# A change to a kernel

A Trainium2 kernel in raw Bass. Each change is traced through the code before it is run; then its result is given, and at the end why.

## The inputs

From the reference program:

~~~python
D_MODEL = 1024
BATCH = 1
SEQ = 512
DEPTH = 2
N_MIXERS = 4
D_FF = 2816
NORM_EPS = 1e-6
N_SUBLAYERS = 3
N_ADA = 3 * N_SUBLAYERS
POOL_WINDOWS = (2, 4, 8, 16)
POOL_GROUP = D_MODEL // len(POOL_WINDOWS)
POOL_MAX_W = max(POOL_WINDOWS)
FOX_HEADS = 16
FOX_HEAD_DIM = D_MODEL // FOX_HEADS
FOX_BLOCK = 128
S5_GROUP = 16
S5_GROUPS = D_MODEL // S5_GROUP
S5_STATE = 64
S5_DT_MIN = 1e-3
S5_DT_MAX = 1e-1
CONV_WIDTH = 3
LAYERS_PER_MIXER = tuple(len(range(m, DEPTH, N_MIXERS)) for m in range(N_MIXERS))
N_BRANCH = 4
BRANCH_WIDTH = 256
MLA_HEADS = 4
MLA_Q_LORA = 384
MLA_KV_LORA = 128
MLA_NOPE = 64
MLA_ROPE = 32
MLA_V = 64
FNET_GROUPS = 4
FNET_GROUP_DIM = 64
DIFF_HEADS = 4
DIFF_HEAD_DIM = 32
HGRN_HEADS = 4
HGRN_KEY_DIM = 64
HGRN_VAL_DIM = 64
HGRN_CHUNK = 64
D_FF_2 = -(-8 * D_MODEL // (3 * 256)) * 256
ROPE_THETA = 10000.0
Q_BLOCK = 128
EPS = 1e-6
IN_TOTAL = sum(IN_WIDTHS)
_drawn_inputs = setup_inputs
def setup_inputs(seed=0):
    out = dict(first_inputs(seed))
    for name, value in second_inputs(seed + 1).items():
        if name != "x":
            out[name + "_2"] = value
    return out
def setup_inputs(seed=0):
    import zlib
    import numpy as np
    out = dict(_drawn_inputs(seed))
    spreads = {}
    factors = {'norm_g': 3.896,
     'pool_scale': 3.194,
     'fox_q_gain': 8.0,
     'fox_k_gain': 8.0,
     'ln_mix_2': 3.004,
     'mla_g_qa_2': 8.0,
     'mla_g_kva_2': 8.0,
     'mla_g_qn_2': 8.0,
     'mla_g_kn_2': 8.0,
     'diff_g_qn_2': 8.0,
     'diff_g_kn_2': 8.0,
     'diff_g_sub_2': 33.15,
     'hgrn_g_on_2': 30.564,
     'ln_ffn_2': 4.047,
     'diff_lk2_2': 3.165}
    for name, (base, spread) in spreads.items():
        noise = np.random.default_rng([zlib.crc32(name.encode()), seed]).standard_normal(out[name].shape)
        drawn = base * np.exp(spread * noise) if base else spread * noise
        out[name] = jnp.asarray(drawn.astype(out[name].dtype))
    for name, factor in factors.items():
        out[name] = (out[name] * factor).astype(out[name].dtype)
    return out
~~~

## The kernel

This version passes the check below. Parts that the changes do not touch are left out, as marked.

~~~python
from contextlib import ExitStack
import numpy as np
import concourse.bass as bass
from concourse import mybir
F32 = mybir.dt.float32
F32R = mybir.dt.float32r
BF16 = mybir.dt.bfloat16
U8 = mybir.dt.uint8
ALU = mybir.AluOpType
ACT = mybir.ActivationFunctionType
AX = mybir.AxisListType
P = 128
S = 512
D = 1024
DC = D // P
FF = 2816
FC = FF // P
TB = S // P
LAYERS = 2
EPS = 1e-6
STAGES = 4
WORDS = 8 * P
DOWN_K = [(0, 8), (8, 8), (16, 6)]
# ... lines 24 to 29 left out
    col, at = {}, 0
# ... lines 31 to 34 left out
        col[name] = at
# ... lines 36 to 43 left out
        self.unit = 0
        self.pair = 0
        self.xchunk = 0
# ... lines 47 to 50 left out
        self.item = 0
        self.block = 0
        self.head = 0
        self.opair = 0
        self.qk = 0
        self.turn = 0
        self.split_o = 0
        self.part = 0
# ... lines 59 to 62 left out
def build(nc, A, out):
    ctx = ExitStack()
    with ctx:
        def sem(name):
            return ctx.enter_context(nc.semaphore(name))
# ... lines 68 to 76 left out
        def at(name, shape, dt, where, extra=0):
            return nc.alloc_sbuf_tensor_at(name, shape, dt, offset=base + off[where] + extra)
        CH = S * 4
# ... lines 80 to 89 left out
        h_hi = at("h_hi", [P, DC * S], F32R, "h")
        h_lo = at("h_lo", [P, DC * S], F32R, "h", DC * CH)
# ... lines 92 to 103 left out
        sq = at("sq", [P, 2 * S], F32, "pairs", 4 * CH)
# ... lines 105 to 114 left out
        ident, ones, blk64, blk32, rot32, rot96, mask = (
            consts[:, CONST[c]:CONST[c] + P] for c in ("ident", "ones", "blk64", "blk32", "rot32", "rot96", "mask"))
        dft = consts[:, CONST["dft"]:CONST["dft"] + 2 * P]
        negident_r = small("negident_r", 16, F32R)
        ident_bf = small("ident_bf", P, BF16)
        mask_bf = small("mask_bf", P, BF16)
# ... lines 121 to 125 left out
        nmax = small("nmax", 16)
        rsum = small("rsum", 16)
        rinv = small("rinv", 16)
# ... lines 129 to 133 left out
        eps = small("eps", 1)
        bank = [ctx.enter_context(nc.psum_tensor(f"bank{i}", [P, S], F32)) for i in range(8)]
        GATE, UP, Y, STAT, MODS = bank[0:2], bank[2:4], bank[4:6], bank[6], bank[7]
# ... lines 137 to 142 left out
        unit_done = sem("unit_done")
# ... lines 144 to 147 left out
        x_written = sem("x_written")
# ... lines 149 to 168 left out
        z_ready = sem("z_ready")
# ... lines 170 to 175 left out
        gln_ready = sem("gln_ready")
        grstd_ready = sem("grstd_ready")
        gnormed = sem("gnormed")
        score_ready = sem("score_ready")
        nmax_ready = sem("nmax_ready")
        exp_ready = sem("exp_ready")
        p_scaled = sem("p_scaled")
        turned = sem("turned")
        pt_ready = [sem("pt_ready_even"), sem("pt_ready_odd")]
        head_done = sem("head_done")
        qk_hi_ready = sem("qk_hi_ready")
# ... lines 187 to 192 stand in the diff
        cum_ready = sem("cum_ready")
        part_done = sem("part_done")
# ... lines 195 to 220 left out
        def chunk(t, i, n=1):
            if isinstance(i, int):
                return t[:, i * S:(i + n) * S]
            return t[:, bass.ds(i * S, n * S)]
# ... lines 225 to 236 left out
        def rbuf(i, rows):
            return chunk((sg, prod)[i % 4 // 2], i % 2)[0:rows]
        def wk(i, m=1):
            return work[:, i * S:(i + m) * S]
        def rk(i):
# ... lines 242 to 255 stand in the diff
            return rk((FOX_QH if kind == "q" else FOX_KH) + c % 2)
        def fox_low(kind, c):
            return rk(FOX_AT[kind] + c % 2)
        fox_cum_parts = rk(FOX_CUM + 1)
        fox_cum_high = [(wk(FOX_CUM)[0:16], fox_cum_parts[r:r + 16]) for r in (0, 64)]
        fox_cum_low = [(wk(FOX_CUM)[0:16], fox_cum_parts[0:16], fox_cum_parts[r + 32:r + 48]) for r in (0, 64)]
        o_hi = at("o_hi", [P, 8 * S], F32R, "work", 28 * CH)
        o_lo = at("o_lo", [P, 8 * S], F32R, "work", 36 * CH)
# ... lines 264 to 269 left out
        def ex(i, m=1):
            return extra[:, i * S:(i + m) * S]
# ... lines 272 to 303 left out
        def diff_attention():
            def rows(m):
# ... lines 306 to 318 left out
        LEVELS = [256, 128, 64, 32, 16, 8, 4, 2, 1, 0]
# ... lines 320 to 323 left out
        def h_scores(hp, c):
            return ex(c) if hp == 0 else (ex(4), ex(5), wk(26), wk(27))[c]
        def fox_head(h):
            r = slice((h % 2) * 64, (h % 2) * 64 + 64)
            c = h // 2
# ... lines 329 to 336 stand in the diff
                return A["ffn_w_in"][l, s], A["ffn_w_out"][l, s]
            return A["w_gate_up_2"][i - 4], A["w_down_2"][i - 4]
# ... lines 339 to 346 left out
        def _(sp):
# ... lines 348 to 357 left out
            def ada_load(m, v, back=0):
# ... lines 359 to 365 left out
                rows = A["ada_w"][n.vec // 9, k * P:(k + 1) * P]
# ... lines 367 to 483 left out
                def link(ins):
                    chain[0] += 1
                    ins.then_inc(win_ready, 1)
                    pool.wait_ge(win_ready, chain[0])
# ... lines 488 to 506 left out
        def _(act):
            n = Tally()
            def convert(rel, i=0, per=STAGES):
# ... lines 510 to 513 left out
                act.wait_ge(w_loaded[slot], 16 * (u // STAGES + 1) + 16 * (per // STAGES) * i)
                if not (isinstance(i, int) and i == 0 and u < 2):
                    act.wait_ge(unit_done, per * i + u - 1)
                nc.scalar.activation(w_hi[:, w * WORDS:(w + 1) * WORDS], stage[:, slot * WORDS:(slot + 1) * WORDS],
                                     ACT.Copy).then_inc(w_hi_ready, 1)
            def squares(d, i=0, per=0):
# ... lines 520 to 525 stand in the diff
                nc.scalar.activation(chunk(sq, d % 2), chunk(x, d + per * i), ACT.Square).then_inc(sq_ready, 1)
            def norm():
                act.wait_ge(stat_ready, n.norm + 1)
                nc.scalar.activation(rstd[:], STAT[:], ACT.Ln, scale=1.0 / D, bias=eps[:, 0:1]).then_inc(ln_ready, 1)
                act.wait_ge(ln_ready, n.norm + 1)
                nc.scalar.activation(rstd[:], rstd[:], ACT.Exp, scale=-0.5).then_inc(rstd_ready, 1)
                n.norm += 1
            def normed(shift):
                for k in range(DC):
                    e = (n.norm - 1) * DC + k
                    act.wait_ge(t_ready, e + 1)
                    nc.scalar.activation(chunk(h_hi, k), chunk(sg, k % 2), ACT.Identity,
                                         bias=shift[:, k:k + 1]).then_inc(h_hi_ready, 1)
            def ffn(i):
# ... lines 540 to 556 left out
                def step_out(j):
                    for c in range(12):
                        last = j == 1 and c == 11
# ... lines 560 to 648 left out
            def output_product(count=DC):
                for d in range(count - 1):
                    convert(d + 2)
                    squares(d)
                squares(count - 1)
                convert(count + 1)
                n.unit += count
                n.xchunk += DC
            def pool_mixer():
                act.dma_start(wk(POOL_R, 4).rearrange("p (g t) -> p g t", g=4), A["window_rc"].partition_broadcast(P)) \
                    .then_inc(rc_loaded, 16)
                for k in range(DC):
                    e = (n.norm - 1) * DC + k
                    act.wait_ge(t_ready, e + 1)
                    nc.scalar.activation(wk(POOL_H + k), chunk(sg, k % 2), ACT.Identity,
                                         bias=shift_of(1)[:, k:k + 1]).then_inc(h_hi_ready, 1)
# ... lines 665 to 675 left out
                n.unit += 4
                n.xchunk += DC
# ... lines 678 to 734 stand in the diff
                nc.scalar.activation(prod[0:16, 0:S], prod[0:16, 0:S], ACT.Exp).then_inc(gate_steps, 1)
                act.wait_ge(gate_steps, 2)
                nc.scalar.activation(prod[0:16, 0:S], prod[0:16, 0:S], ACT.Ln, bias=ones[0:16, 0:1]) \
# ... lines 738 to 776 stand in the diff
            def parts(dsts):
                for dst in dsts:
                    rows, cols = dst.shape
                    act.wait_ge(part_done, n.part + 1)
                    nc.scalar.activation(dst, bank[n.z % 4][0:rows, 0:cols], ACT.Copy).then_inc(z_ready, 1)
                    n.part += 1
                    n.z += 1
            def splits(srcs, oc):
                for c, src in enumerate(srcs):
                    nc.scalar.activation(chunk(o_hi, oc + c), src, ACT.Copy).then_inc(split_hi, 1)
# ... lines 787 to 832 left out
            def mix(l):
# ... lines 834 to 855 left out
                small_norms(diff_sub_norms)
                act.wait_ge(gnormed, n.item)
# ... lines 858 to 863 stand in the diff
                recurrence(0)
                recurrence(1)
# ... lines 866 to 868 left out
                def step(j):
                    for nn in range(2):
                        for c, (kind, d) in enumerate(MERGE_UNITS):
                            rel = nn * 10 + c
# ... lines 873 to 922 left out
        def _(dve):
            n = Tally()
            chain = [0]
            def link(ins):
                chain[0] += 1
                ins.then_inc(dve_chain, 1)
                dve.wait_ge(dve_chain, chain[0])
# ... lines 930 to 997 left out
            def residual(d, y, i=0, per=0):
                cd = coef[:, d + per * i:d + per * i + 1]
                nc.vector.scalar_tensor_tensor(chunk(x, d + per * i), y, cd, chunk(x, d + per * i),
                                               ALU.mult, ALU.add).then_inc(x_written, 1)
            def ffn(i, s):
# ... lines 1003 to 1035 left out
                for j in range(2):
                    for c in range(12):
                        last = j == 1 and c == 11
                        if not last:
                            convert(c + 2, j, 12)
                        if c % 3 == 2:
                            dve.wait_ge(unit_done, n.unit + 12 * j + c + 1)
                            residual(c // 3, Y[(c // 3) % 2][:], j, 4)
                        if last:
                            convert(c + 2, j, 12)
                n.unit += 3 * DC
            def converts(count):
# ... lines 1048 to 1060 stand in the diff
                q = n.square
                rows = it["rows"]
                if q >= 2:
                    dve.wait_ge(gsum_done, q - 1)
                nc.vector.tensor_tensor(chunk(sq, q % 2)[0:rows], it["srcs"][a][0:rows], it["srcs"][a][0:rows],
                                        ALU.mult).then_inc(gsq_ready, 1)
# ... lines 1067 to 1083 left out
                            ins = nc.vector.scalar_tensor_tensor(dst[0:it["rows"]], src[0:it["rows"]],
                                                                 gn[0:it["rows"]], r, ALU.mult, ALU.mult)
# ... lines 1086 to 1093 left out
            def attention(at_):
                heads, causal = at_["heads"], at_["causal"]
                mp = len(heads[0]["maps"])
                def width(b):
                    return (b + 1) * P if causal else S
                def maxima(h):
                    for a in range(mp):
                        for b in range(TB):
                            e = n.block + (h * mp + a) * TB + b
                            col = (h % 2) * 8 + a * 4 + b
                            dve.wait_ge(score_ready, e + 1)
                            nc.vector.tensor_reduce(nmax[:, col:col + 1], bank[b][:, 0:width(b)], AX.X, ALU.max,
                                                    negate=True).then_inc(nmax_ready, 1)
# ... lines 1107 to 1196 left out
                    link(nc.vector.tensor_tensor(t, bank[4 + n.rot % 2][0:r["rows"], :], r["sin"], ALU.mult))
# ... lines 1198 to 1376 left out
            def fox(s):
                def low_weights(kind, c):
                    convert(fox_unit[kind, c] + 2)
                def squared(kind, c):
                    q = 2 * c + (kind == "k")
                    dve.wait_ge(z_ready, fox_unit[kind, c] + 1)
                    if q >= 2:
                        dve.wait_ge(gsum_done, q - 1)
                    src = fox_raw(kind, c)
                    nc.vector.tensor_tensor(chunk(sq, q % 2), src, src, ALU.mult).then_inc(gsq_ready, 1)
                def normed(kind, c):
                    item = 2 * c + (kind == "k")
                    dve.wait_ge(grstd_ready, item + 1)
                    gn = sgain[:, 0:1] if kind == "q" else vec[:, VEC["fox_k"]:VEC["fox_k"] + 1]
                    nc.vector.scalar_tensor_tensor(fox_raw(kind, c), fox_raw(kind, c), gn, rbuf(item, P), ALU.mult,
                                                   ALU.mult).then_inc(gnormed, 1)
                def low(src, hi, lo):
                    dve.wait_ge(qk_hi_ready, n.qk + 1)
                    nc.vector.tensor_tensor(lo, src, hi.bitcast(F32), ALU.subtract).then_inc(qk_ready, 1)
# ... lines 1396 to 1429 stand in the diff
                dve.wait_ge(z_ready, 1)
                f, cum = wk(FOX_F)[0:16], wk(FOX_CUM)[0:16]
                link(nc.vector.tensor_scalar(f, f, vec[0:16, VEC["fox_b"]:VEC["fox_b"] + 1], None, ALU.add))
                link(nc.vector.tensor_scalar(prod[0:16, S:2 * S], f, -1.0, None, ALU.mult))
                nc.vector.tensor_tensor(prod[0:16, 0:S], f, prod[0:16, S:2 * S], ALU.min).then_inc(gate_steps, 1)
                low_weights("q", 0)
                squared("q", 0)
                dve.wait_ge(gate_steps, 3)
                link(nc.vector.scalar_tensor_tensor(f, f, 0.0, prod[0:16, 0:S], ALU.min, ALU.subtract))
# ... lines 1439 to 1488 stand in the diff
            link(nc.vector.tensor_copy(ident_bf[:], ident))
            link(nc.vector.tensor_copy(hmask[:], wk(40, 2)))
            link(nc.vector.memset(negident_r[:].bitcast(F32), 0.0))
            for r in (0, 32, 64, 96):
                link(nc.vector.tensor_scalar(negident_r[r:r + 16, :], ident[r:r + 16, r:r + 16], -1.0, None, ALU.mult))
            nc.vector.tensor_copy(mask_bf[:], mask).then_inc(consts_set, 1)
            logits = vec[:, VEC["lb"]:VEC["lb"] + 8].rearrange("p (a l c) -> p a l c", a=2, l=2)
            big = lbw[:, 0:4].rearrange("p (a c) -> p a c", a=2)
            first = lbw[:, 4:8].rearrange("p (a c) -> p a c", a=2)
# ... lines 1498 to 1539 left out
        def _(pe):
            n = Tally()
            def products(dst, rel, ks, hi, lo, first, last, i=0, per=STAGES, cols=P, col=0, more=False):
                u = n.unit + rel
                w = u % 2
                pe.wait_ge(w_lo_ready, per * i + u + 1)
                for a, k in enumerate(ks):
                    at_ = w * WORDS + a * cols + col
                    wh, wl = w_hi[:, at_:at_ + P], w_lo[:, at_:at_ + P]
                    nc.tensor.matmul(dst, wh, chunk(hi, k), start=first and a == 0, stop=False)
                    nc.tensor.matmul(dst, wh, chunk(lo, k), start=False, stop=False)
                    ins = nc.tensor.matmul(dst, wl, chunk(hi, k), start=False, stop=last and a == len(ks) - 1)
                if not more:
                    ins.then_inc(unit_done, 1)
# ... lines 1554 to 1678 left out
                    def turn(kc):
                        t = n.turn + 4 * h + kc
                        if t >= 2:
                            pe.wait_ge(pt_ready[t % 2], t // 2)
                        for b in range(kc if causal else 0, TB):
                            ins = nc.tensor.transpose(bank[4 + t % 2][:, b * P:(b + 1) * P],
                                                      at_["p"](h, 0)[:, b * S + kc * P:b * S + (kc + 1) * P], ident)
                        ins.then_inc(turned, 1)
                    def weigh(kc):
                        t = n.turn + 4 * h + kc
                        lo = kc * P if causal else 0
                        pe.wait_ge(pt_ready[t % 2], t // 2 + 1)
                        ins = nc.tensor.matmul(ob[rows:rows + 64, lo:S], heads[h]["v"][kc], at_["pt"](kc)[:, lo:S],
                                               start=kc == 0, stop=kc == TB - 1)
                        if kc == TB - 1:
                            ins.then_inc(head_done, 1)
# ... lines 1695 to 1710 left out
            def output_product(hi, lo, ready, count):
                for d in range(DC):
                    if d >= 2:
                        pe.wait_ge(x_written, n.xchunk + d - 1)
                    if d == 0:
                        for k in range(DC):
                            pe.wait_ge(ready, count + k + 1)
                            products(Y[0][:], 0, (k,), hi, lo, k == 0, k == DC - 1, col=k * P, more=k < DC - 1)
                    else:
                        products(Y[d % 2][:], d, range(DC), hi, lo, True, True)
                n.unit += DC
# ... lines 1722 to 1738 left out
                    nc.tensor.matmul(bank[4 + n.rot % 2][0:r["rows"], :], r["rot"], xc, start=True, stop=True) \
# ... lines 1740 to 1780 left out
            def mix(l):
# ... lines 1782 to 1844 left out
                def step(j):
                    for nn in range(2):
                        for c, (kind, d) in enumerate(MERGE_UNITS):
                            rel = nn * 10 + c
# ... lines 1849 to 1853 left out
                            else:
                                if isinstance(j, int) and j == 0 and rel == 1:
                                    pe.wait_ge(split_ready, n.split)
                                    pe.wait_ge(o_ready, n.opair)
                                if not (isinstance(j, int) and j == 0 and n.merge + nn * DC + d == 0):
                                    pe.wait_ge(gated_ready, 16 * j + n.merge + nn * DC + d)
                                for m in range(4):
                                    ks = (4 * j + 2 * nn, 4 * j + 2 * nn + 1)
                                    products(bank[4 + m][:], rel, ks, o_hi, o_lo, True, True, j, 20, cols=4 * P,
                                             col=m * P, more=m < 3)
                looped(pe, 2, step)
                n.unit += 40
# ... lines 1866 to 1974 stand in the diff
                if d >= 4:
                    pe.wait_ge(x_written, d - 3)
                for t in range(TB):
                    ins = nc.tensor.transpose(bank[d % 4][:, t * P:(t + 1) * P],
                                              xin[:, t * D + d * P:t * D + (d + 1) * P], ident)
# ... lines 1980 to 2015 left out
        for kind in ("ffn0", ("pool", "fox")[l], "ffn1"):
# ... lines 2017 to 2061 left out
    first = (i % 32) < 16
# ... lines 2063 to 2069 left out
    scale = (i[:, None] // 64 == i[None] // 64) / np.sqrt(64.0 * S)
# ... lines 2071 to 2086 left out
def kernel(**inputs):
# ... lines 2088 to 2094 left out
    A = {name: nc.dram_tensor(f"in_{name}", a.shape, mybir.dt.from_np(a.dtype), kind="ExternalInput").ap()
# ... lines 2096 to 2100 left out
~~~

## The check

Each version is built for the chip and then run in the instruction-level simulator with its race detector on. The run must end, and the outputs must be finite and agree with the reference within bounds. A version can fail by a data race, a semaphore race, a deadlock, NaN or inf, wrong values, a read of memory that it has not written, or a refusal by the build. The simulator fills memory that was never written with NaN and refuses most reads of bytes that still belong to an earlier tile.

## Change 1, to the kernel above

~~~diff
--- before.py
+++ after.py
@@ -187,6 +187,9 @@
         qk_ready = sem("qk_ready")
         o_hi_ready = sem("o_hi_ready")
         o_ready = sem("o_ready")
+        fox_turned = sem("fox_turned")
+        fox_pt_act = sem("fox_pt_act")
+        fox_pt_dve = sem("fox_pt_dve")
         gate_steps = sem("gate_steps")
         v_turned = sem("v_turned")
         v_ready = sem("v_ready")
@@ -242,14 +245,35 @@
             return work_r[:, i * S:(i + 1) * S]
         POOL_H, POOL_W, POOL_R, POOL_P = 0, 8, 24, 28
         POOL_Y = bank[4:6] + bank[0:4] + bank[6:8]
-        FOX_Q, FOX_QH, FOX_K, FOX_KH, FOX_V, FOX_P, FOX_T, FOX_F, FOX_CUM = 0, 2, 4, 6, 8, 10, 18, 22, 23
+        FOX_Q, FOX_QH, FOX_K, FOX_KH, FOX_V, FOX_P, FOX_F, FOX_CUM = 0, 2, 4, 6, 8, 10, 18, 19
         fox_order = [("f", 0), ("q", 0), ("k", 0), ("v", 0), ("q", 1)]
         for pair_ in range(DC - 1):
             fox_order += [("k", pair_ + 1), ("v", pair_ + 1)] + ([("q", pair_ + 2)] if pair_ + 2 < DC else [])
         fox_unit = {what: rel for rel, what in enumerate(fox_order)}
         FOX_AT = {"q": FOX_Q, "k": FOX_K, "v": FOX_V}
-        def fox_bank(rel):
-            return bank[6 + (rel % 2 if rel < 5 else 0)]
+        def fox_bank(kind, c):
+            return bank[3 if kind != "f" and c % 2 == (kind == "k") else 6]
+        FOX_PAIRS = [((1, 0), (3, 1)), ((2, 0), (2, 1)), ((3, 0), (1, 1)), ((0, 0), (0, 1))]
+        FOX_READS = [((3, 1), 2, 1), ((3, 0), 5, 2), ((1, 0), 6, 4), ((1, 1), 6, 4), ((2, 0), 7, 6), ((0, 0), 7, 6),
+                     ((2, 1), 8, 8), ((0, 1), 8, 8)]
+        def fox_scores(b, r):
+            if b == 3:
+                return bank[4 * r][:]
+            if b == 1:
+                return bank[2][:, r * 256:r * 256 + 256]
+            return bank[1 + 4 * r][:, 0:3 * P] if b == 2 else bank[1 + 4 * r][:, 3 * P:S]
+        def fox_turns(kc, r):
+            if kc == 0:
+                return bank[4 * r][:]
+            if kc == 2:
+                return bank[2][:, r * 256:r * 256 + 256]
+            return bank[1 + 4 * r][:, 0:3 * P] if kc == 1 else bank[1 + 4 * r][:, 3 * P:S]
+        def fox_pt(kc, r):
+            if kc == 2:
+                return ex(2)[:, r * 256:r * 256 + 256]
+            if kc == 0:
+                return ex(3 * r)
+            return ex(1 + 3 * r)[:, 0:3 * P] if kc == 1 else ex(1 + 3 * r)[:, 3 * P:S]
         def fox_raw(kind, c):
             return wk(FOX_AT[kind] + c % 2)
         def fox_high(kind, c):
@@ -329,8 +353,6 @@
             v = [fox_raw("v", c)[:, t * P + (h % 2) * 64:t * P + (h % 2) * 64 + 64] for t in range(TB)]
             return dict(q=(fox_high("q", c)[r], fox_low("q", c)[r]), k=(fox_high("k", c)[r], fox_low("k", c)[r]),
                         v=v, p=wk(FOX_P + 4 * (h % 2), 4))
-        def fox_pt(kc):
-            return wk(FOX_T + kc)
         def ffn_weights(i):
             if i < 4:
                 l, s = i // 2, i % 2
@@ -520,6 +542,8 @@
                 if n.norm == N_NORMS:
                     return
                 e = n.xchunk + d
+                if d + per * i == DC - 1:
+                    nc.scalar.preload_act_table_set("natural_log_exp_and_others")
                 act.wait_ge(x_written, per * i + e + 1)
                 if d + per * i >= 2:
                     act.wait_ge(ss_added, (DC - 1) * (n.xchunk // DC) + d + per * i - 1)
@@ -678,57 +702,55 @@
             def fox():
                 def evict(kind, c):
                     rel = fox_unit[kind, c]
+                    act.wait_ge(unit_done, n.unit + rel + 1)
+                    if kind != "f" and c >= 2:
+                        if kind == "v":
+                            act.wait_ge(head_done, 2 * c - 2)
+                        else:
+                            act.wait_ge(score_ready, 8 * (c - 1))
+                    rows = 16 if kind == "f" else P
+                    dst = wk(FOX_F) if kind == "f" else fox_raw(kind, c)
+                    nc.scalar.activation(dst[0:rows], fox_bank(kind, c)[0:rows, :], ACT.Copy).then_inc(z_ready, 1)
                     convert(rel + 2)
-                    act.wait_ge(unit_done, n.unit + rel + 1)
-                    if kind == "f":
-                        nc.scalar.activation(wk(FOX_F)[0:16], fox_bank(rel)[0:16, :], ACT.Copy).then_inc(z_ready, 1)
-                        return
-                    if kind == "q" and c >= 2:
-                        act.wait_ge(score_ready, TB * (2 * c - 2))
-                    if kind == "k" and c >= 2:
-                        act.wait_ge(score_ready, TB * (2 * c - 2))
-                    if kind == "v" and c >= 2:
-                        act.wait_ge(head_done, 2 * c - 2)
-                    nc.scalar.activation(fox_raw(kind, c), fox_bank(rel)[:], ACT.Copy).then_inc(z_ready, 1)
                 def inverse_root(kind, c):
                     item = 2 * c + (kind == "k")
                     act.wait_ge(gsum_done, item + 1)
                     if item >= 4:
                         act.wait_ge(gnormed, item - 3)
                     r = rbuf(item, P)
-                    nc.scalar.activation(r, bank[3][:], ACT.Ln, scale=1.0 / 64, bias=eps[:, 0:1]).then_inc(gln_ready, 1)
+                    nc.scalar.activation(r, fox_bank(kind, c)[:], ACT.Ln, scale=1.0 / 64, bias=eps[:, 0:1]) \
+                        .then_inc(gln_ready, 1)
                     act.wait_ge(gln_ready, item + 1)
                     nc.scalar.activation(r, r, ACT.Exp, scale=-0.5).then_inc(grstd_ready, 1)
                 def high(kind, c):
                     act.wait_ge(gnormed, 2 * c + (kind == "k") + 1)
                     if c >= 2:
-                        act.wait_ge(score_ready, TB * (2 * c - 2))
+                        act.wait_ge(score_ready, 8 * (c - 1))
                     nc.scalar.activation(fox_high(kind, c), fox_raw(kind, c), ACT.Copy).then_inc(qk_hi_ready, 1)
                 def turned_v(c):
                     act.wait_ge(v_turned, c + 1)
-                    nc.scalar.activation(fox_raw("v", c), bank[3][:], ACT.Copy).then_inc(v_ready, 1)
-                def exps(h):
-                    if h >= 2:
-                        act.wait_ge(turned, 4 * (h - 1))
-                    for b in range(TB):
-                        e = h * TB + b
+                    nc.scalar.activation(fox_raw("v", c), fox_bank("v", c)[:], ACT.Copy).then_inc(v_ready, 1)
+                def exps(c):
+                    if c:
+                        act.wait_ge(fox_turned, 5 * c)
+                    for (b, r), _, most in FOX_READS:
                         width = (b + 1) * P
-                        col = (h % 2) * 8 + b
-                        act.wait_ge(nmax_ready, e + 1)
-                        nc.scalar.activation(fox_head(h)["p"][:, b * S:b * S + width], bank[e % 3][:, 0:width], ACT.Exp,
+                        col = r * 4 + b
+                        act.wait_ge(nmax_ready, 8 * c + most)
+                        nc.scalar.activation(wk(FOX_P + 4 * r, 4)[:, b * S:b * S + width], fox_scores(b, r), ACT.Exp,
                                              bias=nmax[:, col:col + 1],
                                              accum_out=rsum[:, col:col + 1]).then_inc(exp_ready, 1)
-                def copies(h):
-                    for kc in (0, 2):
-                        t = 4 * h + kc
-                        act.wait_ge(turned, t + 1)
-                        if h:
-                            act.wait_ge(head_done, h)
-                        nc.scalar.activation(fox_pt(kc)[:, kc * P:S], bank[4 + t % 2][:, kc * P:S], ACT.Copy) \
-                            .then_inc(pt_ready[0], 1)
-                    if h % 2:
-                        act.wait_ge(head_done, h + 1)
-                        nc.scalar.activation(chunk(o_hi, h // 2), bank[7][:], ACT.Copy).then_inc(o_hi_ready, 1)
+                def copies(c):
+                    if c:
+                        act.wait_ge(head_done, 2 * c)
+                    for r in range(2):
+                        act.wait_ge(fox_turned, 5 * c + r + 1)
+                        nc.scalar.activation(fox_pt(0, r), fox_turns(0, r), ACT.Copy).then_inc(fox_pt_act, 1)
+                    act.wait_ge(fox_turned, 5 * c + 5)
+                    nc.scalar.activation(ex(2), bank[2][:], ACT.Copy).then_inc(fox_pt_act, 1)
+                def split_out(c):
+                    act.wait_ge(head_done, 2 * c + 2)
+                    nc.scalar.activation(chunk(o_hi, c), bank[7][:], ACT.Copy).then_inc(o_hi_ready, 1)
                 evict("f", 0)
                 evict("q", 0)
                 act.wait_ge(gate_steps, 1)
@@ -738,39 +760,39 @@
                     .then_inc(gate_steps, 1)
                 evict("k", 0)
                 inverse_root("q", 0)
-                evict("v", 0)
                 inverse_root("k", 0)
-                turned_v(0)
                 high("q", 0)
                 for cum in fox_cum_high:
                     split_high(cum_ready, 1, *cum)
+                evict("v", 0)
                 high("k", 0)
                 evict("q", 1)
-                exps(0)
-                inverse_root("q", 1)
+                turned_v(0)
                 for c in range(DC):
-                    exps(2 * c + 1)
-                    if c + 1 < DC:
+                    more = c + 1 < DC
+                    if more:
+                        inverse_root("q", c + 1)
+                    exps(c)
+                    if more:
+                        high("q", c + 1)
                         evict("k", c + 1)
-                    copies(2 * c)
-                    if c + 1 < DC:
-                        high("q", c + 1)
                         inverse_root("k", c + 1)
+                        high("k", c + 1)
+                        if c + 2 == DC:
+                            copies(c)
                         evict("v", c + 1)
-                        turned_v(c + 1)
-                        high("k", c + 1)
-                        exps(2 * c + 2)
+                    if c + 2 != DC:
+                        copies(c)
                     if c + 2 < DC:
                         evict("q", c + 2)
-                    copies(2 * c + 1)
-                    if c + 2 < DC:
-                        inverse_root("q", c + 2)
+                    if more:
+                        turned_v(c + 1)
+                    split_out(c)
                 n.unit += len(fox_order)
                 n.z += len(fox_order)
                 n.item += 2 * DC
                 n.square += 2 * DC
                 n.block += TB * 2 * DC
-                n.turn += TB * 2 * DC
                 n.head += 2 * DC
                 n.opair += DC
                 output_product()
@@ -858,6 +880,7 @@
                 splits([wk(DIFF_O + c) for c in range(2)], 4)
                 project([(wk(c), P) for c in range(4)])
                 project([(wk(c), P) for c in range(4, 10)], ACT.Sigmoid)
+                nc.scalar.preload_act_table_set("natural_log_exp_and_others")
                 act.wait_ge(f_ready, l + 1)
                 nc.scalar.activation(wk(H_F, 4), wk(H_F, 4), ACT.Ln).then_inc(lnf_ready, 1)
                 parts([token_rows(H_V, t) for t in range(TB)])
@@ -1048,13 +1071,13 @@
                 for c in range(count):
                     convert(c + 2)
                 n.unit += count
-            def output_product():
+            def output_product(dsts=[Y[d % 2] for d in range(DC)]):
                 for d in range(DC - 1):
                     convert(d + 2)
                     dve.wait_ge(unit_done, n.unit + d + 1)
-                    residual(d, Y[d % 2][:])
+                    residual(d, dsts[d][:])
                 dve.wait_ge(unit_done, n.unit + DC)
-                residual(DC - 1, Y[(DC - 1) % 2][:])
+                residual(DC - 1, dsts[DC - 1][:])
                 convert(DC + 1)
                 n.unit += DC
             def square(it, a):
@@ -1396,34 +1419,30 @@
                     n.qk += 1
                 def low_of(kind, c):
                     low(fox_raw(kind, c), fox_high(kind, c), fox_low(kind, c))
-                def maxima(h):
-                    for b in range(TB):
-                        e = h * TB + b
-                        col = (h % 2) * 8 + b
-                        dve.wait_ge(score_ready, e + 1)
-                        nc.vector.tensor_reduce(nmax[:, col:col + 1], bank[e % 3][:, 0:(b + 1) * P], AX.X, ALU.max,
-                                                negate=True).then_inc(nmax_ready, 1)
-                def normalise(h):
-                    col = (h % 2) * 8
-                    dve.wait_ge(exp_ready, (h + 1) * TB)
-                    link(nc.vector.reciprocal(rinv[:, col:col + 4], rsum[:, col:col + 4]))
-                    for b in range(TB):
-                        p = fox_head(h)["p"][:, b * S:b * S + (b + 1) * P]
-                        nc.vector.tensor_scalar(p, p, rinv[:, col + b:col + b + 1], None, ALU.mult) \
-                            .then_inc(p_scaled, 1)
-                def copies(h):
-                    for kc in (1, 3):
-                        t = 4 * h + kc
-                        dve.wait_ge(turned, t + 1)
-                        if h:
-                            dve.wait_ge(head_done, h)
-                        nc.vector.tensor_copy(fox_pt(kc)[:, kc * P:S], bank[4 + t % 2][:, kc * P:S]) \
-                            .then_inc(pt_ready[1], 1)
-                    if h % 2:
-                        c = h // 2
-                        dve.wait_ge(o_hi_ready, c + 1)
-                        nc.vector.tensor_tensor(chunk(o_lo, c), bank[7][:], chunk(o_hi, c).bitcast(F32),
-                                                ALU.subtract).then_inc(o_ready, 1)
+                def maxima(c, first, last):
+                    for i, ((b, r), scored, _) in enumerate(FOX_READS):
+                        if first <= i < last:
+                            col = r * 4 + b
+                            dve.wait_ge(score_ready, 8 * c + scored)
+                            nc.vector.tensor_reduce(nmax[:, col:col + 1], fox_scores(b, r), AX.X, ALU.max,
+                                                    negate=True).then_inc(nmax_ready, 1)
+                def normalise(c):
+                    dve.wait_ge(exp_ready, 8 * c + 8)
+                    link(nc.vector.reciprocal(rinv[:, 0:8], rsum[:, 0:8]))
+                    for (b, r), _, _ in FOX_READS:
+                        p = wk(FOX_P + 4 * r, 4)[:, b * S:b * S + (b + 1) * P]
+                        col = r * 4 + b
+                        nc.vector.tensor_scalar(p, p, rinv[:, col:col + 1], None, ALU.mult).then_inc(p_scaled, 1)
+                def copies(c):
+                    if c:
+                        dve.wait_ge(head_done, 2 * c)
+                    for r in range(2):
+                        dve.wait_ge(fox_turned, 5 * c + r + 3)
+                        nc.vector.tensor_copy(ex(1 + 3 * r), bank[1 + 4 * r][:]).then_inc(fox_pt_dve, 1)
+                def split_out(c):
+                    dve.wait_ge(o_hi_ready, c + 1)
+                    nc.vector.tensor_tensor(chunk(o_lo, c), bank[7][:], chunk(o_hi, c).bitcast(F32),
+                                            ALU.subtract).then_inc(o_ready, 1)
                 link(nc.vector.tensor_scalar(sgain[:, 0:1], vec[:, VEC["fox_q"]:VEC["fox_q"] + 1], 64.0 ** -0.5, None,
                                              ALU.mult))
                 low_weights("f", 0)
@@ -1439,50 +1458,49 @@
                 link(nc.vector.memset(prod[0:16, S:2 * S], 1.0))
                 link(nc.vector.memset(fox_cum_parts.bitcast(F32), 0.0))
                 nc.vector.tensor_tensor_scan(cum, prod[0:16, S:2 * S], f, 0.0, ALU.mult, ALU.add).then_inc(cum_ready, 1)
+                squared("k", 0)
                 low_weights("k", 0)
-                squared("k", 0)
                 normed("q", 0)
-                low_weights("v", 0)
                 normed("k", 0)
                 low_of("q", 0)
                 for cum in fox_cum_low:
                     low(*cum)
+                low_weights("v", 0)
                 low_of("k", 0)
+                squared("q", 1)
                 low_weights("q", 1)
-                squared("q", 1)
-                maxima(0)
-                normed("q", 1)
                 for c in range(DC):
-                    normalise(2 * c)
-                    maxima(2 * c + 1)
-                    if c + 1 < DC:
+                    more = c + 1 < DC
+                    maxima(c, 0, 2)
+                    if more:
+                        normed("q", c + 1)
+                    maxima(c, 2, 8)
+                    if more:
+                        squared("k", c + 1)
+                    normalise(c)
+                    if more:
                         low_weights("k", c + 1)
-                        squared("k", c + 1)
-                    copies(2 * c)
-                    if c + 1 < DC:
                         low_of("q", c + 1)
                         normed("k", c + 1)
+                        low_of("k", c + 1)
+                        if c + 2 == DC:
+                            copies(c)
                         low_weights("v", c + 1)
-                        low_of("k", c + 1)
-                    normalise(2 * c + 1)
-                    if c + 1 < DC:
-                        maxima(2 * c + 2)
+                    if c + 2 != DC:
+                        copies(c)
                     if c + 2 < DC:
+                        squared("q", c + 2)
                         low_weights("q", c + 2)
-                        squared("q", c + 2)
-                    copies(2 * c + 1)
-                    if c + 2 < DC:
-                        normed("q", c + 2)
+                    split_out(c)
                 n.unit += len(fox_order)
                 n.z += len(fox_order)
                 n.item += 2 * DC
                 n.square += 2 * DC
                 n.block += TB * 2 * DC
-                n.turn += TB * 2 * DC
                 n.head += 2 * DC
                 n.opair += DC
                 coefficients(s)
-                output_product()
+                output_product([bank[3], bank[6]] + [Y[d % 2] for d in range(2, DC)])
             link(nc.vector.memset(zero[:], 0.0))
             link(nc.vector.memset(eps[:], EPS))
             dve.wait_ge(consts_loaded, 48)
@@ -1866,109 +1884,133 @@
                 n.merge += 32
                 output_product(m_hi, m_lo, m_ready, DC * l)
             def fox():
-                def unit(kind, c):
-                    rel = fox_unit[kind, c]
-                    pe.wait_ge(z_ready, rel - 1 if rel < 5 else rel)
-                    products(fox_bank(rel)[:], rel, range(DC), h_hi, h_lo, True, True)
+                def unit(kind, c, k0=0, k1=DC):
+                    if k0 == 0:
+                        if kind == "k":
+                            pe.wait_ge(v_ready, c) if c else pe.wait_ge(z_ready, 1)
+                        elif kind == "v":
+                            pe.wait_ge(gln_ready, 2 * c + 1)
+                        else:
+                            pe.wait_ge(gln_ready, 2 * c)
+                    products(fox_bank(kind, c)[:], fox_unit[kind, c], range(k0, k1), h_hi, h_lo, k0 == 0, k1 == DC,
+                             col=k0 * P, more=k1 < DC)
                 def stat(kind, c):
                     item = 2 * c + (kind == "k")
                     pe.wait_ge(gsq_ready, item + 1)
-                    if item:
-                        pe.wait_ge(gln_ready, item)
-                    if kind == "q" and c:
-                        pe.wait_ge(v_ready, c)
-                    nc.tensor.matmul(bank[3][:], blk64, chunk(sq, item % 2), start=True, stop=True) \
+                    nc.tensor.matmul(fox_bank(kind, c)[:], blk64, chunk(sq, item % 2), start=True, stop=True) \
                         .then_inc(gsum_done, 1)
                 def turn_v(c):
                     pe.wait_ge(z_ready, fox_unit["v", c] + 1)
-                    pe.wait_ge(gln_ready, 2 * c + 2)
                     for t in range(TB):
-                        ins = nc.tensor.transpose(bank[3][:, t * P:(t + 1) * P], fox_raw("v", c)[:, t * P:(t + 1) * P],
-                                                  ident)
+                        ins = nc.tensor.transpose(fox_bank("v", c)[:, t * P:(t + 1) * P],
+                                                  fox_raw("v", c)[:, t * P:(t + 1) * P], ident)
                     ins.then_inc(v_turned, 1)
-                def scores(h):
-                    if h % 2 == 0:
-                        pe.wait_ge(qk_ready, 4 + h)
-                    head = fox_head(h)
-                    for b in range(TB):
-                        e = h * TB + b
-                        width = (b + 1) * P
-                        if e >= 3:
-                            pe.wait_ge(exp_ready, e - 2)
-                        q_hi, q_lo = (part[:, b * P:(b + 1) * P] for part in head["q"])
-                        k_hi, k_lo = (part[:, 0:width] for part in head["k"])
-                        dst = bank[e % 3][:, 0:width]
-                        nc.tensor.matmul(dst, q_hi, k_hi, start=True, stop=False)
-                        nc.tensor.matmul(dst, q_hi, k_lo, start=False, stop=False)
-                        nc.tensor.matmul(dst, q_lo, k_hi, start=False, stop=False)
-                        r = h % 2 * 64
-                        minus = negident_r[r:r + 48, h:h + 1].to_broadcast([48, P])
-                        nc.tensor.matmul(dst, minus, fox_cum_parts[r:r + 48, 0:width], start=False, stop=False)
-                        nc.tensor.matmul(bank[e % 3][:, b * P:width], ident_bf[:], mask_bf[:], start=False, stop=True) \
-                            .then_inc(score_ready, 1)
-                def outputs(h):
-                    pe.wait_ge(p_scaled, (h + 1) * TB)
-                    head = fox_head(h)
-                    rows = (h % 2) * 64
-                    c = h // 2
-                    def turn(kc):
-                        t = 4 * h + kc
-                        if t >= 2:
-                            pe.wait_ge(pt_ready[t % 2], t // 2)
-                        for b in range(kc, TB):
-                            ins = nc.tensor.transpose(bank[4 + t % 2][:, b * P:(b + 1) * P],
-                                                      head["p"][:, b * S + kc * P:b * S + (kc + 1) * P], ident)
-                        ins.then_inc(turned, 1)
-                    def weigh(kc):
-                        t = 4 * h + kc
-                        pe.wait_ge(pt_ready[t % 2], t // 2 + 1)
-                        ins = nc.tensor.matmul(bank[7][rows:rows + 64, kc * P:S], head["v"][kc],
-                                               fox_pt(kc)[:, kc * P:S], start=kc == 0, stop=kc == TB - 1)
-                        if kc == TB - 1:
-                            ins.then_inc(head_done, 1)
-                    if h % 2 == 0:
-                        pe.wait_ge(v_ready, c + 1)
-                        if c:
-                            pe.wait_ge(o_ready, c)
-                    turn(0)
-                    for kc in range(1, TB):
-                        turn(kc)
-                        weigh(kc - 1)
-                    weigh(TB - 1)
-                first_pair([bank[6][:], bank[7][:]], (16, P))
-                unit("k", 0)
+                def scores(c):
+                    pe.wait_ge(qk_ready, 4 + 2 * c)
+                    def term(b, r, t):
+                        dst, width = fox_scores(b, r), (b + 1) * P
+                        at_ = slice(r * 64, r * 64 + 64)
+                        q_hi, q_lo = (part[at_, b * P:(b + 1) * P] for part in (fox_high("q", c), fox_low("q", c)))
+                        k_hi, k_lo = (part[at_, 0:width] for part in (fox_high("k", c), fox_low("k", c)))
+                        if t == 0:
+                            nc.tensor.matmul(dst, q_hi, k_hi, start=True, stop=False)
+                        elif t == 1:
+                            nc.tensor.matmul(dst, q_hi, k_lo, start=False, stop=False)
+                        elif t == 2:
+                            nc.tensor.matmul(dst, q_lo, k_hi, start=False, stop=False)
+                        elif t == 3:
+                            h = 2 * c + r
+                            minus = negident_r[r * 64:r * 64 + 48, h:h + 1].to_broadcast([48, P])
+                            nc.tensor.matmul(dst, minus, fox_cum_parts[r * 64:r * 64 + 48, 0:width], start=False,
+                                             stop=False)
+                        else:
+                            nc.tensor.matmul(dst[:, b * P:width], ident_bf[:], mask_bf[:], start=False, stop=True) \
+                                .then_inc(score_ready, 1)
+                    for pair in FOX_PAIRS:
+                        if pair[1] == (1, 1):
+                            pe.wait_ge(score_ready, 8 * c + 1)
+                        for t in range(5):
+                            for b, r in pair:
+                                term(b, r, t)
+                def turns(c):
+                    pe.wait_ge(p_scaled, 8 * c + 8)
+                    for kcs in ((0,), (1, 3), (2,)):
+                        for r in range(2):
+                            for kc in kcs:
+                                for b in range(kc, TB):
+                                    p = wk(FOX_P + 4 * r + b)[:, kc * P:(kc + 1) * P]
+                                    ins = nc.tensor.transpose(fox_turns(kc, r)[:, (b - kc) * P:(b - kc + 1) * P], p,
+                                                              ident)
+                            if kcs != (2,) or r:
+                                ins.then_inc(fox_turned, 1)
+                def weigh(c):
+                    pe.wait_ge(v_ready, c + 1)
+                    if c:
+                        pe.wait_ge(o_ready, c)
+                    for kc in (0, 1, 3, 2):
+                        for r in range(2):
+                            if kc == 1:
+                                pe.wait_ge(fox_pt_dve, 2 * c + r + 1)
+                            elif kc != 3:
+                                pe.wait_ge(fox_pt_act, 3 * c + (3 if kc else r + 1))
+                            rows = slice(r * 64, r * 64 + 64)
+                            v = fox_raw("v", c)[:, kc * P + r * 64:kc * P + r * 64 + 64]
+                            ins = nc.tensor.matmul(bank[7][rows, kc * P:S], v, fox_pt(kc, r), start=kc == 0,
+                                                   stop=kc == 2)
+                            if kc == 2:
+                                ins.then_inc(head_done, 1)
+                first_pair([fox_bank("f", 0)[:], fox_bank("q", 0)[:]], (16, P))
+                unit("k", 0, 0, 5)
                 stat("q", 0)
-                unit("v", 0)
+                unit("k", 0, 5)
+                unit("v", 0, 0, 5)
                 stat("k", 0)
+                unit("v", 0, 5)
+                unit("q", 1)
                 turn_v(0)
-                unit("q", 1)
-                scores(0)
                 stat("q", 1)
-                for c in range(DC):
-                    scores(2 * c + 1)
-                    if c + 1 < DC:
-                        unit("k", c + 1)
-                    outputs(2 * c)
-                    if c + 1 < DC:
-                        stat("k", c + 1)
-                        unit("v", c + 1)
-                        turn_v(c + 1)
-                        scores(2 * c + 2)
+                for c in range(DC - 1):
+                    scores(c)
+                    unit("k", c + 1)
+                    unit("v", c + 1, 0, 5)
+                    stat("k", c + 1)
                     if c + 2 < DC:
-                        unit("q", c + 2)
-                    outputs(2 * c + 1)
+                        unit("v", c + 1, 5)
+                        unit("q", c + 2, 0, 4)
+                        turns(c)
+                        unit("q", c + 2, 4)
+                    else:
+                        turns(c)
+                        unit("v", c + 1, 5)
+                    turn_v(c + 1)
+                    weigh(c)
                     if c + 2 < DC:
                         stat("q", c + 2)
+                scores(DC - 1)
                 n.unit += len(fox_order)
                 n.z += len(fox_order)
                 n.item += 2 * DC
                 n.square += 2 * DC
                 n.block += TB * 2 * DC
-                n.turn += TB * 2 * DC
                 n.head += 2 * DC
                 n.opair += DC
                 n.qk += 2 * DC + 2
-                output_product(o_hi, o_lo, o_ready, 0)
+                early = (bank[3], bank[6])
+                pe.wait_ge(v_ready, DC)
+                for d in range(2):
+                    for k in range(DC - 1):
+                        pe.wait_ge(o_ready, k + 1)
+                        products(early[d][:], d, (k,), o_hi, o_lo, k == 0, False, col=k * P, more=True)
+                turns(DC - 1)
+                weigh(DC - 1)
+                pe.wait_ge(o_ready, DC)
+                for d in range(2):
+                    products(early[d][:], d, (DC - 1,), o_hi, o_lo, False, True, col=(DC - 1) * P)
+                for d in range(2, DC):
+                    if d >= 4:
+                        pe.wait_ge(x_written, n.xchunk + d - 1)
+                    products(Y[d % 2][:], d, range(DC), o_hi, o_lo, True, True)
+                n.unit += DC
             pe.wait_ge(consts_loaded, 48)
             pe.wait_ge(x_loaded, 16)
             for d in range(DC):
~~~

### Trace

1. The hunks in order.
 - New semaphores `fox_turned`, `fox_pt_act`, `fox_pt_dve`.
 - `FOX_T` goes, `FOX_F` moves 22→18, `FOX_CUM` 23→19; `fox_bank(kind, c)` yields bank 3 or 6; `FOX_READS`, `fox_scores`, `fox_turns`, `fox_pt` (now in `ex(0..4)`) are new.
 - `squares` and `mix` gain `preload_act_table_set`.
 - Act `fox`: evictions, exps per pair, copies, `split_out`. DVE `fox`: maxima, normalise, copies; `output_product(dsts)`. PE `fox`: banks 0,1,2,4,5 for scores and transposes, 3 and 6 for units, stats and V, 7 for outputs; the first two output chunks go early into banks 3 and 6.

2. Bank map. `c % 2 == (kind == "k")` gives bank 3 for q odd→no: q,c=0: 0==False true→3; q,c=1→6; k,c=0: 0==True false→6; k,c=1→3; v as q: v0→3, v1→6. f→6. Sequence per bank: bank 6: f, k0 and its stat, q1, q1 stat, v1, v1 turned, k2, stat k2, q3. Bank 3: q0, stat q0, v0, turn v0, k1, stat k1, q2, stat q2, v2.

3. Do the unit waits cover those reuses? `unit("k",0)` waits `z_ready`≥1: f evicted, bank 6 free. stat q0 waits `gsq_ready`≥1, and DVE's `squared` waits z_ready of q0, so bank 3 was read. v0 waits `gln_ready`≥1: Ln of item 0 read bank 3. stat k0: `gsq_ready`≥2, after k0 eviction. q1 waits `gln_ready`≥2, bank 6 free. turn_v(0) waits v0 evicted. k1 waits `v_ready`≥1, bank 3 free. v1 waits `gln_ready`≥3 (item 2, q1's stat in bank 6). q2 waits `gln_ready`≥4 (k1, bank 3). Closed by those counts.

4. `gln_ready` is signalled on Act in order item 0,1,2,...; `z_ready` by evict order f,q0,k0,v0,q1,k1,v1,q2, matching `fox_order`. Act issues v0's evict after `high("q",0)`; order f,q0,k0,v0,q1 holds. `n.item` offsets start at 0 in this block, as the bare counts require.

5. Is z_ready used by DVE gated as before? `squared("k",0)` now comes after the scan, before `low_weights("k",0)`; sq slot 1. `squared("q",1)` q=2 waits `gsum_done`≥1. `squared("k",1)` q=3 waits ≥2. sq is overwritten only after its stat. Good.

6. Score banks per pair. (1,0) bank 2 columns 0:256; (3,1) bank 4; (2,0) bank 1 cols 0:384; (2,1) bank 5 0:384; (3,0) bank 0; (1,1) bank 2 256:512; (0,0) bank 1 384:512; (0,1) bank 5 384:512. `start=True` clears bits for a whole 2 KiB bank on the quadrants written. (1,0) group in bank 2 ends in pair 1; (1,1) starts in pair 3: closed groups, data kept. (2,0) ends before (0,0) starts. Interleaved groups within a pair lie in different banks: 2/4, 1/5, 0/2, 1/5. So no open group loses bits.

7. Interleaving row tiles: r=0 operands at partitions 0–63, r=1 at 64–127, different row groups, running concurrently. The Trainium skill's PSUM page says two row tiles may not write one bank at once. Pair 3: (3,0) bank 0 on row tile 0, (1,1) bank 2 on row tile 1. Bank 2 was last written by (1,0), whose final mask matmul spans 128 rows; `score_ready`≥8c+1 waits for it. Pair 4: bank 1 r=0, after (2,0), same row tile; bank 5 r=1. Within a group, the 64-row terms and the mask matmul with K=128 in the same bank follow the pattern of the passing code. The `minus` term has 48 rows, starting at r*64, spanning quadrants inside the same half.

8. Score indices. Issue order of score_ready: (1,0)1,(3,1)2,(2,0)3,(2,1)4,(3,0)5,(1,1)6,(0,0)7,(0,1)8. FOX_READS: (3,1) needs 2, (3,0) 5, (1,0) 6, (1,1) 6, (2,0) 7, (0,0) 7, (2,1) 8, (0,1) 8. A read of bank 2 waits until both halves are written; bank 1 until 7; bank 5 until 8: no PE write collides. `most` counts maxima: (3,1) needs 1, (3,0) 2, then both of bank 2 (4), bank 1 (6), bank 5 (8). So exp on a bank starts after DVE's maxima on it end. Position i of FOX_READS is maxima i+1: (1,0) and (1,1) are 3 and 4. Consistent.

9. Score bank reuse at pair c+1: banks 0,1,2,4,5 hold the transposes of pair c. At its start PE's `scores(c+1)` waits `qk_ready`≥4+2(c+1) only, after `weigh(c)`. `weigh` waited `fox_pt_act`≥3c+3 and `fox_pt_dve`≥2c+2, so all five banks have been copied out. Turns overwrite the scores: `p_scaled`≥8c+8 follows `exp_ready`≥8c+8. Closed.

10. Turns. kc=0: 4 blocks into bank 0/4, signals 1,2. Then (1,3) per r: bank 1/5, kc=1 three blocks at 0:384, kc=3 one at 384:512, signals 3,4. kc=2: two blocks into bank 2, r=0 and r=1, one signal, 5. Act waits 5c+1, 5c+2, 5c+5; DVE 5c+3, 5c+4. `kcs != (2,) or r` is right. Copies of bank 2 in full cover ex(2) with both halves; `fox_pt(1,r)` reads ex(1+3r)[:,0:384], ex 1 and 4; kc=0 ex 0 and 3; five chunks of `extra`. Whether ex(0..4) are free and hold something live is in left-out lines; `h_scores` uses `ex(4), ex(5)`, so the range exists.

11. weigh: transposed P at kc has columns (b-kc)*P, destination bank 7 `[kc*P:S]`: widths 512, 384, 128, 256 agree. Stop on kc=2, last. start at kc=0 clears bank 7 on quadrants of rows only, so r=1 leaves r=0 intact. fox_pt_act 3c+1, +2, +3 map. `o_ready`≥c frees bank 7 after split_out(c-1).

12. Normalise of pair c+1's exps against P in use: exps(c) waits `fox_turned`≥5c, every transpose done. rsum columns: exps(c+1) writes rsum 0:8 while normalise(c) reads rsum; fox_turned≥5(c+1) follows p_scaled, which follows it. nmax: maxima(c+1) overwrites column while exps(c) reads? DVE normalise(c) waited `exp_ready`≥8c+8. rinv follows DVE order with `link`; normalise(c+1)'s reciprocal overwrites rinv after the earlier tensor_scalars, WAR, separated by waits on exp_ready≥8c+16, which depends on p_scaled.

13. Evict guards: q,k c≥2 wait `score_ready`≥8(c-1): pairs up to c-2 complete. Act evict("q",c+2) comes after exps(c); fox_raw q is also read as K side? `low` is written to FOX_AT (raw location itself), so scores(c-2) is the last reader. For q2: score_ready≥8. v: `head_done`≥2c-2, weigh(c-2). Fine. raw k at c=2 is overwritten while DVE reads raw c=0? DVE's low_of precedes qk_ready and score.

14. Deadlock check, middle trip c=0. PE: scores(0), k1 (needs v_ready≥1; Act turned_v(0) precedes loop), v1 0:5 needs gln≥3: Act inverse_root(q1) is before exps(0), needs stat(q1), issued earlier. stat k1 needs gsq: DVE squared(k1) before normalise, needs z_ready k1: Act evict after exps(0) and `high("q",1)`, which needs gnormed 3, by DVE normed("q",1) between maxima, which needs grstd. Fine. v1 5:, q2 needs gln≥4: Act inverse_root(k1) needs stat. turns(0) needs p_scaled: DVE normalise(0). Weight conversions: `products` needs w_lo of unit q2 = index 7; low convert in DVE low_weights("k",1) converts unit rel 5+2=7, after normalise(0). Act evict("k",1) converts 7. Good. v1 is unit 6: converted by evict("q",1), low_weights("q",1). turn_v(1) needs z_ready v1: Act evict("v",1) comes after high(k1), before copies(0); high(k1) needs gnormed 4, DVE normed("k",1), fine. weigh needs copies: Act copies(0) after evict(v1)+convert(8), which needs unit_done of unit 6. DVE low_weights("v",1) converts 8 before copies. Convert 8 waits the unit u-2=6 done: done before turns. Fine. DVE low_weights(q2) converts 9, needs unit 7, done. squared q2 waits z of q2: Act evict("q",2) after copies(0). PE stat(q2) is after weigh(0). Closed.

15. c=6: no q8. PE: scores(6), k7, v7 0:5, stat k7, turns(6), v7 5:, turn_v(7), weigh. Act copies(6) before evict(v7); v7's weight conversion: order ends ...q7,k7,v7; v7's hi converted by evict("q",7). Fine. Act evict(k7) converts output unit 0, evict(v7) output unit 1; both need earlier units done, v7 done before.

16. End. c=7: PE scores(7), then early products d=0: o_ready k+1 up to 7; split_out(6) runs on both engines before exps(7)? Act: turned_v(7), split_out(6), then exps(7). DVE likewise before maxima(7). Early banks 3, 6: v7 in bank 6 read by turned_v, `v_ready`≥8; bank 3 held k7 stat, Ln done since gnormed. d=0 with `more=True` leaves unit_done unsignalled; weights slots 0 and 1 both stay live, until the last (DC-1,) products. Hi/lo of d=1 are unit_1, converted before. convert 2 comes after unit 0's done. DVE residual reads banks 3 and 6 via dsts. Y[0]=bank 4 for d=2, after copies of pair 7; d≥4 waits x_written ≥ xchunk+d-1, i.e. chunk d-2. Correct. `start=k==0` on one accumulation in each bank: banks 3 and 6 separate.

17. Later users of bank 3 and 6: STAT is bank 6; does squares' stat matmul follow the residual of d=1? The norm's statistics follow all x written or at least sq; the sum into STAT by PE begins with chunk 0's square, possibly before residual d=1 reads bank 6. Lines that sum STAT are left out (`ss_added` waits). Is it on PE? `ss_added` at (DC-1)*.. counts DC-1 adds, so DVE or Pool adds the squares and PE's ones-matmul into STAT comes only after chunks 0 to 6 of x. Closed by that count of seven.

18. FOX_F=18, FOX_CUM=19, so fox_cum_parts = rk(20). P holds 10..17. 18,19,20 do not overlap. o_hi starts at 28.

19. preload call: `natural_log_exp_and_others` in `squares` for `d + per*i == DC-1`. In looped ffn, i may be a register: `d + per*i == DC-1` would then be an expression compared; the neighbour `if d + per * i >= 2` already evaluates the like, and the printed `j == 0` tests are guarded by isinstance. With step(j) looped, the passing `>=2` implies the range is concrete or the compare is tolerated. The method's existence on `nc.scalar` rests on the builder. Square in the set with exp and ln: filler functions appear in every set per the Trainium skill.

20. Forecast: the riskiest new access is the transposes of pair c overwriting banks 0,1,2,4,5, closed by `pe.wait_ge(p_scaled, 8 * c + 8)`; a second risk is the concurrent row tiles in bank 2, closed by `score_ready`≥8c+1. No fault follows from the printed lines, so the version is expected to pass.

Verdict before the run: it passes the check (chance of passing: 72 in 100).

### Result

The version passed the check. It also gave the right result on a Trainium2 chip.

## Why change 1 passed

A near version failed with a data race:

~~~text
PsumBankConflict: PSUM bank conflict (core 0): PE WRITE(bank2) and the earlier PE WRITE(bank2) both use PSUM bank 2, partitions 0-31, and nothing orders them: the earlier instruction is PE instruction #5147 and engine PE is only synchronized with PE instructions through #5108. PSUM collision: two Tensor Engine matmuls from different row tiles (stationary operands at SBUF partitions 0 and 64, tiling mode 64x128) write the same PSUM bank quadrant (partitions 0-127 and 0-127) without ordering. The PE array runs different row tiles of one tiling mode concurrently; on trn2 this is NRT error 1004 (PSUM_COLLISION) at 4 or more fp32 columns per matmul and silently wrong sums at 1-2 columns.
[cut]
~~~

From that version to this one (the hunks that bear on the fault; 6 others are left out):

~~~diff
--- before.py
+++ after.py
@@ -254,5 +254,7 @@
         def fox_bank(kind, c):
             return bank[3 if kind != "f" and c % 2 == (kind == "k") else 6]
-        FOX_BLOCKS = [(3, 0), (3, 1), (2, 0), (2, 1), (0, 0), (0, 1), (1, 0), (1, 1)]
+        FOX_PAIRS = [((1, 0), (3, 1)), ((2, 0), (2, 1)), ((3, 0), (1, 1)), ((0, 0), (0, 1))]
+        FOX_READS = [((3, 1), 2, 1), ((3, 0), 5, 2), ((1, 0), 6, 4), ((1, 1), 6, 4), ((2, 0), 7, 6), ((0, 0), 7, 6),
+                     ((2, 1), 8, 8), ((0, 1), 8, 8)]
         def fox_scores(b, r):
             if b == 3:
@@ -1927,11 +1927,10 @@
                             nc.tensor.matmul(dst[:, b * P:width], ident_bf[:], mask_bf[:], start=False, stop=True) \
                                 .then_inc(score_ready, 1)
-                    for b in (3, 2, 0):
+                    for pair in FOX_PAIRS:
+                        if pair[1] == (1, 1):
+                            pe.wait_ge(score_ready, 8 * c + 1)
                         for t in range(5):
-                            for r in range(2):
+                            for b, r in pair:
                                 term(b, r, t)
-                    for r in range(2):
-                        for t in range(5):
-                            term(1, r, t)
                 def turns(c):
                     pe.wait_ge(p_scaled, 8 * c + 8)
~~~

Block b=1 is the only one whose two heads share a score bank: `return bank[2][:, r * 256:r * 256 + 256]`. Head r=0 has its 64-row operands at partition 0, head r=1 at partition 64, so they are different row tiles, and disjoint columns do not help. The deciding rule stands in the message and in the Trainium skill's PSUM page: two row tiles may not write one bank and quadrant at once, and software must order them.

`FOX_PAIRS` places (1, 0) in the first pair and (1, 1) in the third. Before the third, `pe.wait_ge(score_ready, 8 * c + 1)` waits for the first increment of the pair, which is the mask matmul closing (1, 0). Every other bank keeps one row tile: banks 0 and 1 take r=0, banks 4 and 5 take r=1.

The near version ran `term(1, r, t)` for r=0 and then r=1 with no wait between them. Its message names bank 2, operands at partitions 0 and 64, and an earlier #5147 with PE synchronised only through #5108. The pair is likely a 64-row term of (1, 0) and one of (1, 1). The 128-row mask matmul between them did not count as ordering. The kernel before the change reused a score bank only after `pe.wait_ge(exp_ready, e - 2)`.

The trace in hindsight. Step 7 decided it: it named the row-tile rule, saw that bank 2 serves both heads, and closed it with `score_ready`≥8c+1; step 8's counts recount correctly. Step 20 ranked that risk second, behind the transposes.

Unprinted lines carry three closures: step 10 (whether `ex(0..4)` are free), step 17 (how STAT is summed) and part of step 19 (the looped index and the builder's method). Step 19 also guessed about Square: the ScalarE page's filler list names relu, copy, identity and abs. Step 7 left the 128-row mask matmul beside 64-row terms to "the pattern of the passing code". The pass settles these for the simulator, and the chip's right result shows no harm there.

To carry over. When heads with stationary operands at partitions 0 and 64 are interleaved on the tensor engine, list the row tiles of one tiling mode that write each PSUM bank quadrant; where two share one, look for a semaphore wait or an explicit drain between them, since disjoint columns and issue order are not enough.
